# A change to a kernel

A Trainium2 kernel in raw Bass. Each change is traced through the code before it is run; then its result is given, and at the end why.

## The inputs

From the reference program:

~~~python
D_MODEL = 1024
BATCH = 1
SEQ = 512
DEPTH = 1
DEC_BATCH = 8
DEC_SEQ = 4
PAST_LEN = 4096
PAGE_SIZE = 128
CHUNK = 128
D_A = D_MODEL
H_A = 4
DH_A = D_A // H_A
D_RNN = D_MODEL
H_B = 8
BLK_B = D_RNN // H_B
CONV_W = 4
LRU_C = 8.0
N_GROUPS = 4
E_PER_GROUP = 8
N_EXPERTS = N_GROUPS * E_PER_GROUP
D_EXPERT = 256
TOP_K_INNER = 2
EPS = 1e-6
D_IN = 2 * D_A + D_RNN + 2 * D_MODEL
SPLITS = (D_A, 2 * D_A, 2 * D_A + D_RNN, 2 * D_A + D_RNN + D_MODEL)
kernel_name = 'hybrid_gmlp_rglru_hmoe_step'
_drawn_inputs = setup_inputs
def setup_inputs(seed: int = 0) -> dict:
    key = jax.random.key(seed)
    ks = jax.random.split(key, 32)
    f32 = jnp.float32
    nrm = lambda k, shape, scale: jax.random.normal(k, shape, f32) * scale
    a_c = jax.random.uniform(ks[10], (DEPTH, D_RNN), f32, 0.9, 0.999)
    a0 = a_c ** (1.0 / LRU_C)
    return {
        'x_prompt': nrm(ks[0], (BATCH, SEQ, D_MODEL), 1.0),
        'x_sample': nrm(ks[1], (DEC_BATCH, DEC_SEQ, D_MODEL), 1.0),
        'state_lru_h': nrm(ks[2], (DEPTH, DEC_BATCH, D_RNN), 0.5),
        'state_conv': nrm(ks[3], (DEPTH, DEC_BATCH, CONV_W - 1, D_RNN), 1.0),
        'norm1': 1.0 + nrm(ks[4], (DEPTH, D_MODEL), 0.05),
        'w_in': nrm(ks[5], (DEPTH, D_MODEL, D_IN), D_MODEL ** -0.5),
        'ln_g': 1.0 + nrm(ks[6], (DEPTH, D_A), 0.05),
        'ln_b': nrm(ks[7], (DEPTH, D_A), 0.05),
        'w_s': nrm(ks[8], (DEPTH, H_A, CHUNK, CHUNK), CHUNK ** -0.5),
        'b_s': 1.0 + nrm(ks[9], (DEPTH, H_A, CHUNK), 0.1),
        'conv_w': nrm(ks[11], (DEPTH, CONV_W, D_RNN), CONV_W ** -0.5),
        'conv_b': nrm(ks[12], (DEPTH, D_RNN), 0.02),
        'lru_lambda': jnp.log(a0) - jnp.log1p(-a0),
        'w_rg_a': nrm(ks[13], (DEPTH, H_B, BLK_B, BLK_B), BLK_B ** -0.5),
        'b_rg_a': nrm(ks[14], (DEPTH, H_B, BLK_B), 0.02),
        'w_rg_x': nrm(ks[15], (DEPTH, H_B, BLK_B, BLK_B), BLK_B ** -0.5),
        'b_rg_x': nrm(ks[16], (DEPTH, H_B, BLK_B), 0.02),
        'w_out': nrm(ks[17], (DEPTH, D_MODEL, D_MODEL), D_MODEL ** -0.5),
        'norm2': 1.0 + nrm(ks[18], (DEPTH, D_MODEL), 0.05),
        'w_route_group': nrm(ks[19], (DEPTH, D_MODEL, N_GROUPS), D_MODEL ** -0.5),
        'b_route_group': nrm(ks[20], (DEPTH, N_GROUPS), 0.01),
        'w_route_expert': nrm(ks[21], (DEPTH, D_MODEL, N_EXPERTS), D_MODEL ** -0.5),
        'b_route_expert': nrm(ks[22], (DEPTH, N_EXPERTS), 0.01),
        'w_gate': nrm(ks[23], (DEPTH, N_EXPERTS, D_MODEL, D_EXPERT), D_MODEL ** -0.5),
        'w_up': nrm(ks[24], (DEPTH, N_EXPERTS, D_MODEL, D_EXPERT), D_MODEL ** -0.5),
        'w_down': nrm(ks[25], (DEPTH, N_EXPERTS, D_EXPERT, D_MODEL), D_EXPERT ** -0.5),
        'norm_f': 1.0 + nrm(ks[26], (D_MODEL,), 0.05),
    }
def setup_inputs(seed=0):
    import zlib
    import numpy as np
    out = dict(_drawn_inputs(seed))
    spreads = {}
    factors = {'b_rg_a': 5.34, 'b_rg_x': 5.368, 'b_route_group': 8.0, 'b_route_expert': 3.867}
    for name, (base, spread) in spreads.items():
        noise = np.random.default_rng([zlib.crc32(name.encode()), seed]).standard_normal(out[name].shape)
        drawn = base * np.exp(spread * noise) if base else spread * noise
        out[name] = __import__('jax').numpy.asarray(drawn.astype(out[name].dtype))
    for name, factor in factors.items():
        out[name] = (out[name] * factor).astype(out[name].dtype)
    return out
~~~

## The kernel

This version passes the check below. Parts that the changes do not touch are left out, as marked.

~~~python
from contextlib import ExitStack
import concourse.bass as bass
from concourse import mybir
P = 128
D = 1024
KT = D // P
SEQ = 512
NT = SEQ // P
DB, DS = 8, 4
S = DB * DS
TA = SEQ + S
TILES = NT + 1
# ... lines 13 to 34 left out
RAW = 4
OUTC = 36
LENGTHS = (0, 1, 2, 3, NT)
READ = (1, 0, 2, NT - 1)
# ... lines 39 to 56 left out
        self.eng, self.sem, self.base, self.n = eng, sem, 0, 0
    def then(self, ins):
        self.n += 1
        ins.then_inc(self.sem, 1)
        self.eng.wait_ge(self.sem, self.base + self.n)
# ... lines 62 to 73 left out
def build(nc, x, wmix, wgate, chan, wst, bs, rows, wr, br, wmoe, y, vp, vs, st):
    xnd = nc.dram_tensor("xnd", (TA, D), F32, kind="Internal").ap()
    ytok = nc.dram_tensor("ytok", (2 * TA, D), F32, kind="Internal").ap()
    def at(name, offset, shape, dt=F32):
        return nc.alloc_sbuf_tensor_at(name, shape, dt, offset=BASE + offset)
    K = 1024
    BASE = -(-nc.sbuf_base // 64) * 64
    GU = KT * 512
    EW = GU + 2 * D
    wslot = [[at(f"wslot{q}{s}", (first + s * 24) * K, [P, EW]) for s in range(2)]
             for q, first in enumerate((0, 98, 48))]
    xh = at("xh", 48 * K, [P, KT, SEQ], F32R)
    xl = at("xl", 64 * K, [P, KT, SEQ], F32R)
    zT = at("zT", 80 * K, [P, KT, TA])
    R_V = 162 * K
    v = at("v", 0, [P, TILES, D])
    x1 = at("x1", R_V, [P, TILES, D])
    tw = TA * 4
    XRW = 3 + SEQ + DB * 7
    (XC, A, TR, TI, M, U, U1, GA) = [at(n, R_V + i * tw, [P, TA]) for i, n in
                                     enumerate(("xc", "a", "tr", "ti", "m", "u", "u1", "ga"))]
    XR = at("xr", R_V + 8 * tw, [P, XRW])
    R_M = 98 * K
    mh = at("mh", R_M, [P, KT, SEQ], F32R)
    ml = at("ml", R_M + 16 * K, [P, KT, SEQ], F32R)
# ... lines 99 to 105 stand in the diff
    R_W = 130 * K
    raw = at("raw", R_W, [P, RAW, KT, P])
    wh = at("wh", R_W + 16 * K, [P, 2, D], F32R)
    wl = at("wl", R_W + 24 * K, [P, 2, D], F32R)
    wh2 = at("wh2", 72 * K, [P, D], F32R)
    wl2 = at("wl2", 76 * K, [P, D], F32R)
    wv = at("wv", 20 * K, [P, 2, 2, D], F32R)
    R_T = R_W + 8 * K
    posh = at("posh", R_T, [P, 2, TILES, P], BF16)
    colh = at("colh", R_T + 2560, [P, 2, TILES, PAIRS], BF16)
    toks = at("toks", R_T + 2880, [P, 2, 2, TILES, 2, PAIRS], BF16)
    pick = at("pick", R_T + 4160, [P, 2, TILES, NE])
    rsk = at("rsk", R_T + 5440, [P, 3, 2, TILES, PAIRS], BF16)
    junk2 = at("junk2", 96 * K, [P, 512])
    yf = at("yf", 122 * K, [P, TILES, D])
    gy = at("gy", 48 * K, [P, 2, TILES, D])
    nf = at("nf", 88 * K, [P, D])
    junk3 = at("junk3", 92 * K, [P, D])
    R_E = R_W + 16 * K
    xg = at("xg", R_E, [P, D])
    xgT = at("xgT", R_E + 4 * K, [P, KT, P])
    yo = at("yo", R_E + 8 * K, [P, D])
    hs = at("hs", R_E + 12 * K, [P, FE])
    hm = at("hm", R_E + 13 * K, [P, FE])
    hT = at("hT", R_E + 14 * K, [P, 2, P])
    at7, at1 = at("at7", 182 * K, [P, 7, 512]), at("at1", 96 * K, [P, 512])
    AHEAD = [at7[:, n, :] for n in range(7)] + [at1[:]]
    top = [196 * K]
# ... lines 134 to 141 left out
    ident = small("ident", [P, P])
    ones = small("ones", [P, P], F32)
# ... lines 144 to 151 left out
    xs = small("xs", [P, KT, S])
# ... lines 153 to 156 left out
    csp = small("csp", [P, KT, 2])
    hb = small("hb", [P, KT, 2])
    hln = small("hln", [P, KT, 2])
    t8 = small("t8", [P, 5, KT])
    top[0] = max(top[0], late + 8 * K)
# ... lines 162 to 184 left out
    rstd = small("rstd", [P, TILES])
# ... lines 186 to 207 left out
    cnt17 = small("cnt17", [1, EXTRA])
    rsp = small("rsp", [P, 3, TILES], BF16)
    rsr = small("rsr", [P, TILES])
    rt = small("rt", [P, PAIRS])
    rtx = small("rtx", [P, XC_])
    idx = small("idx", [P, 2, PAIRS], U32)
    idxx = small("idxx", [P, 2, XC_], U32)
    colg = small("colg", [P, 1], U32)
    coly = small("coly", [P, 1], U32)
    nxi = small("nxi", [1, 1 + EXTRA], I32)
    warm = small("warm", [P, 1])
    turn = small("turn", [P, 4])
    eps = small("eps", [P, 1])
    dgs = at("dgs", upper_at, [S, 2, S])
    WH, WL = (wh[:, 0, :], wh[:, 1, :], wh2[:]), (wl[:, 0, :], wl[:, 1, :], wl2[:])
    VH, VL = (wh[:, 0, :], wh[:, 1, :], wv[:, 0, 0, :], wv[:, 1, 0, :]), (wl[:, 0, :], wl[:, 1, :], wv[:, 0, 1, :], wv[:, 1, 1, :])
    assert BASE + top[0] <= nc.sbuf_usable_end, top[0] / K
    with ExitStack() as ctx:
        ps = ctx.enter_context(nc.psum_tensor("ps", [P, 8, 512], F32))
        def sem(name):
# ... lines 228 to 233 stand in the diff
        ahead_in = sem("ahead_in")
        last_in = [sem("last_in0"), sem("last_in1")]
        last_gu_in = [sem("last_gu_in0"), sem("last_gu_in1")]
        gw_in = sem("gw_in")
        xres_in = [sem("xres_in_a"), sem("xres_in_b")]
        bd_in = sem("bd_in")
        masks = sem("masks")
        xn_stored = sem("xn_stored")
        xg_in = sem("xg_in")
        y_out = sem("y_out")
        back_in = [[sem(f"back_in{n}_{k}") for k in range(2)] for n in range(NT)]
        rs_mm = sem("rs_mm")
        bt_ready = sem("bt_ready")
        vo_ready = sem("vo_ready")
        v_stored = sem("v_stored")
        done_out = sem("done_out")
        held = sem("held")
        act_s = sem("act_s")
        dve_s = sem("dve_s")
        pool_s = sem("pool_s")
# ... lines 254 to 260 left out
        xs_ready = sem("xs_ready")
        hi_ready = sem("hi_ready")
        lo_ready = sem("lo_ready")
        unit_done = sem("unit_done")
        vsum = sem("vsum")
        vfold = sem("vfold")
        v_gelu = sem("v_gelu")
# ... lines 268 to 271 left out
        sproj_sb = sem("sproj_sb")
# ... lines 273 to 304 left out
        ex_out = sem("ex_out")
# ... lines 306 to 343 left out
        fin_ready = sem("fin_ready")
        so_ready = sem("so_ready")
        block = ctx.enter_context(nc.Block())
        def rowsof(t):
            return S if t == NT else P
        xp_tiles = [x[t * P:t * P + rowsof(t), :] for t in range(TILES)]
        y_tiles = [y[t * P:t * P + rowsof(t), :] for t in range(TILES)]
        NCONST = 16 * 8
        def v_banks(half):
            return ([0, 1, 2, 3], 4, 6) if half == 0 else ([5, 7, 0, 1], 2, 3)
        O_BANKS = ((0, 1), (2, 5))
        O_ROWS = (6, 7)
        def unit_at(n):
            half, u = ORDER_A[n - O_FIRST] if n < O_FIRST + UNITS_O else divmod(n - O_FIRST - UNITS_O, 4)
            return O_FIRST + ORDER_A.index((half, u))
        TB = (5, 7, 6, 5, 7, 6, 5, 7)
        PARTS = ((0, GU // 2), (GU // 2, GU), (GU, EW))
        LAST_GU = ((GU // 2, 3 * GU // 4), (3 * GU // 4, GU))
        LAST_DOWN = ((GU, GU + D), (GU + D, EW))
        ZB = (4, 5, 2, 3)
        LAST_BANK = (4, 2, 6)
# ... lines 365 to 370 stand in the diff
            return (n - O_FIRST) % 3
        def row(t, m):
            return t.rearrange("p (a n) -> p a n", a=1).broadcast_to([P, m, t.shape[1]])
        def lg_at(p):
            return ps[0:rowsof(TILE_AT[p]), LGB[p], p * NL:(p + 1) * NL]
        @block.sync
        def _(sp_):
            e = sp_
            def tile_in(t):
                e.dma_start(xt[0:rowsof(t), t, :], xp_tiles[t]).then_inc(x_in[t], 16)
# ... lines 381 to 387 stand in the diff
            e.dma_start(ch[:], chan).then_inc(const_in, 16)
            e.dma_start(lng[:], rows[0:1, :].broadcast_to([P, D])).then_inc(const_in, 16)
            e.dma_start(lnb[:], rows[1:2, :].broadcast_to([P, D])).then_inc(const_in, 16)
            e.dma_start(wsT[:], wst).then_inc(const_in, 16)
            e.dma_start(bsh[:], bs.broadcast_to([P, HEADS * P]).rearrange("p (h t) -> p h t", h=HEADS)).then_inc(const_in, 16)
            e.dma_start(wrt[:], wr).then_inc(const_in, 16)
            e.dma_start(brt[:], br.broadcast_to([P, NL])).then_inc(const_in, 16)
            e.wait_ge(masks, 1)
            for b in range(DB):
                e.dma_start(bdiag[4 * b:4 * b + 4, :, 4 * b:4 * b + 4],
                            wst[0:4, :, 0:4]).then_inc(bd_in, 16)
            for n in range(4, 12):
                e.wait_ge(lo_ready, n - 3)
                e.wait_ge(rows_mm, (n - 4) // 2 + 1)
                e.dma_start(raw[:, n % RAW, :, :], wmix[n]).then_inc(raw_in[n % RAW], 16)
            def expert(q, s, n):
                for part in range(3):
                    expert_part(q, s, n, part)
            def expert_part(q, s, n, part):
                lo, hi = PARTS[part]
# ... lines 408 to 424 left out
            def step_in(n):
                e.wait_ge(lo_ready, n - 3)
                if n < O_FIRST + UNITS_O + RAW:
                    e.wait_ge(rows_mm, UNITS_V // 2 + (1, 1, 2, 3, 2, 3, 4, 4)[n - O_FIRST - RAW])
                e.dma_start(raw[:, n % RAW, :, :], wmix[unit_at(n)]).then_inc(raw_in[n % RAW], 16)
# ... lines 430 to 455 left out
            e.wait_ge(unit_done, STEPS)
# ... lines 457 to 520 left out
            e.dma_start(nf[:], rows[2:3, :].broadcast_to([P, D])).then_inc(const_in, 16)
# ... lines 522 to 537 left out
        def _(g):
            own = Steps(g, pool_s)
            g.memset(bdiag[:], 0.0).then_inc(masks, 1)
            own.then(g.memset(ident[:], 0.0))
            g.affine_select(out=ident[:], in_=ident[:], compare_op=ALU.not_equal, fill=1.0, base=0,
                            pattern=[[-1, P]], channel_multiplier=1).then_inc(masks, 1)
# ... lines 544 to 549 left out
            i.then_inc(masks, 1)
            g.memset(ones[:], 1.0).then_inc(masks, 1)
            own.then(g.memset(upper[:], 1.0))
            g.affine_select(out=upper[:], in_=upper[:], compare_op=ALU.is_gt, fill=0.0, base=0,
                            pattern=[[1, P]], channel_multiplier=-1).then_inc(masks, 1)
            g.wait_ge(const_in, NCONST - 16)
            g.affine_select(out=wsT[:], in_=wsT[:], compare_op=ALU.is_ge, fill=0.0, base=0,
                            pattern=[[0, HEADS], [1, P]], channel_multiplier=-1).then_inc(masks, 1)
            g.wait_ge(bd_in, 16 * DB)
            g.affine_select(out=bdiag[:], in_=bdiag[:], compare_op=ALU.is_ge, fill=0.0, base=0,
                            pattern=[[0, HEADS], [1, S]], channel_multiplier=-1).then_inc(masks, 1)
# ... lines 561 to 563 left out
            g.memset(cum[:, 0, :].rearrange("p (e a) -> p e a", a=2)[:, :, 1:2], ODD / P).then_inc(masks, 1)
# ... lines 565 to 571 left out
            g.wait_ge(unit_done, STEPS)
# ... lines 573 to 611 left out
                scatter(idx, slice(n, n + 1), n + 1)
            with g.Fori(0, nx + (TAIL - 2)) as m:
                g.wait_ge(xgT_mm, FIRST + m + (HEAD + 2))
                g.sem_inc(held, 1)
                gather(idxx, bass.ds(m + 2, 1), m + (HEAD + 2))
                scatter(idxx, bass.ds(m, 1), m + (HEAD + 1))
            g.wait_ge(yo_sb, FIRST + nx + (PAIRS - 1))
            g.sem_inc(held, 1)
            scatter_at(idx[:, 1, PAIRS - 2:PAIRS - 1])
        @block.scalar
        def _(a):
            own = Steps(a, act_s)
            for first_one in (sproj_sb, xr_ev, u_ev, ga_ev, gates_ev, yo_sb, hT_sb):
                a.sem_inc(first_one, FIRST)
            def split_hi(n, slot, hslot, count):
                a.wait_ge(raw_in[slot], count)
                a.activation(WH[hslot], raw[:, slot, :, :].rearrange("p k c -> p (k c)"),
                             ACT.Copy).then_inc(hi_ready, 1)
            def v_hi(n):
                a.wait_ge(raw_in[n % RAW], 16 * (n // RAW + 1))
                if n >= 4:
# ... lines 633 to 638 stand in the diff
                for b in range(2):
                    a.wait_ge(xT_ready, 2 * t + b + 1)
                    a.activation(xh[:, 4 * b:4 * b + 4, t * P:(t + 1) * P],
                                 ps[:, TB[2 * t + b], :].rearrange("p (k c) -> p k c", k=4), ACT.Copy).then_inc(xh_ready, 1)
            def x_squares(t):
                r = rowsof(t)
                a.wait_ge(x_in[t], 16)
                a.activation(junk[0:r, :], xt[0:r, t, :], ACT.Square, accum_out=ss[0:r, t:t + 1]).then_inc(sq_ready, 1)
            def x_root(t):
                r = rowsof(t)
                a.wait_ge(sq_ready, 2 * t + 1)
                a.activation(rstd[0:r, t:t + 1], ss[0:r, t:t + 1], ACT.Sqrt, scale=1.0 / D, bias=eps[0:r, :]).then_inc(sq_ready, 1)
            x_squares(0)
            x_root(0)
            v_hi(0)
            x_hi(0)
            x_squares(1)
            x_root(1)
            v_hi(1)
            x_squares(2)
# ... lines 659 to 669 left out
            a.activation(t8[:, 1, :], t8[:, 0, :], ACT.Exp, scale=-1.0).then_inc(ex_out, 1)
            def v_rows_out(half, tiles):
                c = slice(half * 512, half * 512 + 512)
                for t in tiles:
                    a.activation(v[:, t, c], ps[:, v_banks(half)[0][t], :], ACT.Gelu_apprx_tanh).then_inc(v_gelu, 1)
            for n in range(4, 7):
                v_hi(n)
            a.wait_ge(unit_done, 4)
            v_rows_out(0, range(2))
            a.activation(sp[:], ps[:, v_banks(0)[1], :], ACT.Copy).then_inc(vsum, 1)
# ... lines 680 to 682 left out
            a.activation(v[0:S, NT, 0:512], ps[0:S, v_banks(0)[2], :], ACT.Gelu_apprx_tanh).then_inc(v_gelu, 1)
            a.wait_ge(unit_done, 6)
            split_hi(None, 0, 0, 48)
            split_hi(None, 1, 1, 48)
            a.wait_ge(unit_done, 8)
            a.activation(sp[:], ps[:, v_banks(1)[1], :], ACT.Copy).then_inc(vsum, 1)
            v_rows_out(1, range(NT))
            a.wait_ge(vfold, 2)
            a.activation(v[0:S, NT, 512:1024], ps[0:S, v_banks(1)[2], :], ACT.Gelu_apprx_tanh).then_inc(v_gelu, 1)
            a.wait_ge(ms_ready, 1)
            a.activation(rstd[:], ss[:], ACT.Sqrt).then_inc(sq_ready, 1)
            with a.Fori(0, KT) as j:
# ... lines 695 to 700 left out
                a.wait_ge(unit_done, j * 4 + 9)
# ... lines 702 to 709 left out
                a.wait_ge(unit_done, j * 4 + 10)
# ... lines 711 to 716 left out
                a.wait_ge(unit_done, j * 4 + 11)
# ... lines 718 to 728 left out
                cp, cn = csp[:, bass.ds(j, 1), 0], csp[:, bass.ds(j, 1), 1]
# ... lines 730 to 734 left out
                a.wait_ge(unit_done, j * 4 + 12)
# ... lines 736 to 753 left out
            for m in range(2 * UNITS_O):
                n = O_FIRST + m
                a.wait_ge(unit_done, n)
# ... lines 757 to 764 left out
                if n + 2 < STEPS:
                    split_hi(None, (n + 2) % RAW, split_at(n + 2), 16 * ((n + 2) // RAW + 1))
# ... lines 767 to 777 left out
                if m == 9:
# ... lines 779 to 781 left out
                    a.activation(rstd[:, 0:3], ss[:, 0:3], ACT.Sqrt).then_inc(n2_rt, 1)
# ... lines 783 to 792 left out
            a.activation(rstd[:, 3:5], ss[:, 3:5], ACT.Sqrt).then_inc(n2_rt, 1)
# ... lines 794 to 797 left out
            a.activation(r4[:], r4[:], ACT.Exp).then_inc(ex_out, 1)
            a.wait_ge(ex_in, 3)
            a.activation(r1[:, 3, :], r1[:, 2, :], ACT.Exp).then_inc(ex_out, 1)
            def expert_pass(G, scale):
                a.activation(warm[:], ones[:, 0:1], ACT.Silu)
# ... lines 803 to 818 left out
            a.activation(warm[:], ones[:, 0:1], ACT.Sqrt)
            a.dma_start(st, so[:]).then_inc(done_out, 16)
            for n, t in enumerate(LENGTHS):
# ... lines 822 to 834 left out
                a.activation(rstd[0:r, t:t + 1], ss[0:r, t:t + 1], ACT.Sqrt, scale=1.0 / D, bias=eps[0:r, :]).then_inc(fin_sq, 1)
        @block.vector
        def _(d):
            own = Steps(d, dve_s)
            for first_one in (conv_done, ya_done, merged, xgT_sb, hm_ready):
                d.sem_inc(first_one, FIRST)
            def split_lo(hslot, slot, count):
                d.wait_ge(hi_ready, count)
                d.tensor_tensor(WL[hslot], raw[:, slot, :, :].rearrange("p k c -> p (k c)"),
                                WH[hslot].bitcast(F32), ALU.subtract).then_inc(lo_ready, 1)
            d.memset(eps[:], EPS)
            d.memset(ss[:], float(D)).then_inc(ss_ready, 1)
            def v_lo(n):
                d.wait_ge(hi_ready, n + 1)
                d.tensor_tensor(VL[n % 4], raw[:, n % RAW, :, :].rearrange("p k c -> p (k c)"),
                                VH[n % 4].bitcast(F32), ALU.subtract).then_inc(lo_ready, 1)
            def x_lo(t):
                for b in range(2):
                    d.wait_ge(xh_ready, 2 * t + b + 1)
                    part = slice(4 * b, 4 * b + 4), slice(t * P, t * P + P)
                    d.tensor_tensor(xl[:, part[0], part[1]], ps[:, TB[2 * t + b], :].rearrange("p (k c) -> p k c", k=4),
                                    xh[:, part[0], part[1]].bitcast(F32), ALU.subtract).then_inc(xl_ready, 1)
            for t in range(TILES):
                r = rowsof(t)
# ... lines 859 to 866 stand in the diff
                    x_lo(t)
            d.wait_ge(xT_ready, 2 * NT + 1)
            d.tensor_copy(xs[:].rearrange("p k s -> p (k s)"), ps[:, 3, 0:KT * S]).then_inc(xs_ready, 1)
            d.wait_ge(const_in, NCONST - 16)
            own.then(d.tensor_scalar(hb[:], ch[:, :, C_BA:C_BA + 2], 0.5, None, ALU.mult))
            own.then(d.tensor_scalar(bsh[:], bsh[:], 0.5, None, ALU.mult))
# ... lines 873 to 893 stand in the diff
                d.scalar_tensor_tensor(out=bterm[:, j, :], in0=ps[:, 7, h * P:(h + 1) * P], scalar=hln[:, j, 1:2],
# ... lines 895 to 900 stand in the diff
                own.then(d.tensor_scalar(iota[:], iota[:], -1.0, None, ALU.add))
                d.tensor_scalar(caps[:], iota[:, 1:MAXCHUNK], float(CAP), None, ALU.mult)
                block = iota[:].rearrange("p (b r) -> p b r", r=32)[:, :, 0:8]
                place = slots[:].rearrange("p (b e w) -> p b e w", b=4, e=8)
                for w in range(0, 4, 2):
                    d.tensor_scalar(place[:, :, :, w], block, float(8 * w), None, ALU.add)
                    own.then(d.tensor_scalar(turn[:], block[:, :, 0], 2.0, float(8 * w + 15), ALU.mult, ALU.add))
                    own.then(d.scalar_tensor_tensor(out=place[:, :, :, w + 1], in0=block, scalar=-1.0,
                                                    in1=bc(turn[:], 8), op0=ALU.mult, op1=ALU.add))
                own.then(d.tensor_scalar(slots[:, CAP:P], slots[:, CAP:P], ODD - CAP, None, ALU.add))
                own.then(d.reduce_sum(r1[:, 7, 0:1], upper[:], axis=AX))
                for y_ in range(2):
                    for s in range(2):
                        for p in range(TILES):
                            d.tensor_scalar(tokv[:, y_, s, p:p + 1], r1[:, 7, 0:1], 1.0,
                                            NOWHERE - (P - 1) - TILE_AT[p] * P - y_ * s * TA, ALU.mult, ALU.add)
                d.tensor_tensor(halves2[:], ident[:, 0:NL], ident[:, CAP:CAP + NL], ALU.add)
                own.then(d.memset(mcnt[:], 0.0))
                d.tensor_copy(onesb[:], ones[:])
                own.then(d.tensor_copy(upperb[:], upper[:]))
                tv = tokv[:].rearrange("p y s t -> p (y s t)")
                hi_ = tokc[:, 0].rearrange("p y s t -> p (y s t)")
                own.then(d.tensor_copy(hi_, tv))
                own.then(d.tensor_tensor(tokc[:, 1].rearrange("p y s t -> p (y s t)"), tv, hi_, ALU.subtract))
                own.then(d.tensor_tensor(wrt[:], wrt[:], ch[:, :, C_G2:C_G2 + 1].broadcast_to([P, KT, NL]), ALU.mult))
                d.memset(ssa[:], float(D) / 2).then_inc(so_ready, 1)
            own.then(d.memset(bnag[:], 1.0))
            for n in range(4, UNITS_V):
                v_lo(n)
            for t in range(TILES):
                d.wait_ge(v_gelu, t + 1)
                own.then(d.bn_stats(bnst[0:rowsof(t), t, 0, :], v[0:rowsof(t), t, 0:512]))
# ... lines 933 to 938 stand in the diff
                own.then(d.bn_stats(bnst[0:r, t, 1, :], v[0:r, t, 512:1024]))
                i = d.bn_aggr(bnag[0:r, t, :], bnst[0:r, t, :, :])
            own.then(i)
            d.tensor_scalar(ss[:], bnag[:, :, 1], EPS, None, ALU.add).then_inc(ms_ready, 1)
            d.wait_ge(sq_ready, 2 * TILES + 1)
            own.then(d.reciprocal(rstd[:], rstd[:]))
            for t in range(TILES):
                r = rowsof(t)
                d.tensor_scalar(v[0:r, t, :], v[0:r, t, :], bnag[0:r, t, 0:1], rstd[0:r, t:t + 1],
                                ALU.subtract, ALU.mult).then_inc(v_ready, 1)
            split_lo(0, 2, UNITS_V + 3)
            own.then(d.memset(XR[:, 0:3], 0.0))
            xrs = XR[:, 3 + SEQ:XRW].rearrange("p (b s) -> p b s", b=DB)
            smp = lambda t: t[:, SEQ:TA].rearrange("p (b s) -> p b s", b=DB)
            def early_lo(n):
                split_lo(split_at(n), n % RAW, n + 1)
            def convolution(j):
                col = lambda c, n=1: ch[:, bass.ds(j, 1), c:c + n].rearrange("p a c -> p (a c)")
                d.wait_ge(gates_mm, FIRST + j)
                own.then(d.tensor_copy(xrs[:, :, 0:3], col(C_ST, 24).rearrange("p (b s) -> p b s", b=DB)))
# ... lines 959 to 1020 left out
            d.wait_ge(bt_ready, KT)
            for j in range(KT):
                d.wait_ge(z_mm, j + 1)
                d.scalar_tensor_tensor(
                    out=zT[:, j, 0:SEQ].rearrange("p (c t) -> p c t", c=NT),
                    in0=ps[:, ZB[j % 4], :].rearrange("p (c t) -> p c t", c=NT), scalar=hln[:, j, 0:1],
                    in1=bterm[:, j:j + 1, :].broadcast_to([P, NT, P]), op0=ALU.mult, op1=ALU.add).then_inc(z_ready, 1)
            for j in range(KT):
                d.wait_ge(z_mm, KT + 1)
                d.scalar_tensor_tensor(
                    out=zT[:, j, SEQ:TA].rearrange("p (b s) -> p b s", b=DB),
                    in0=ps[:, ZB[0], j * S:(j + 1) * S].rearrange("p (b s) -> p b s", b=DB), scalar=hln[:, j, 0:1],
                    in1=bterm[:, j:j + 1, 0:DS].broadcast_to([P, DB, DS]), op0=ALU.mult, op1=ALU.add).then_inc(z_ready, 1)
# ... lines 1034 to 1059 left out
            def bc2(t, n):
                return t.rearrange("p s (t a) -> p s t a", a=1).broadcast_to([P, t.shape[1], t.shape[2], n])
# ... lines 1062 to 1069 left out
            def route_groups(a, b):
                for p in range(a, b):
                    r = rowsof(TILE_AT[p])
                    i = d.scalar_tensor_tensor(out=lg[0:r, p, :], in0=lg_at(p), scalar=rstd[0:r, p:p + 1], in1=brt[0:r, :],
# ... lines 1074 to 1077 left out
                own.then(d.scalar_tensor_tensor(
                    out=lg[:, a:b, NG:NL].rearrange("p t (g e) -> p t g e", e=EG),
                    in0=oh[:, a:b, :].rearrange("p t (g o) -> p t g o", o=1).broadcast_to([P, b - a, NG, EG]), scalar=-MASKED,
# ... lines 1081 to 1108 left out
            def rstd_parts(a, b):
                own.then(d.tensor_copy(rsp[:, 0, a:b], rstd[:, a:b]))
                own.then(d.tensor_tensor(rsr[:, a:b], rstd[:, a:b], rsp[:, 0, a:b], ALU.subtract))
                own.then(d.tensor_copy(rsp[:, 1, a:b], rsr[:, a:b]))
                own.then(d.tensor_tensor(rsp[:, 2, a:b], rsr[:, a:b], rsp[:, 1, a:b], ALU.subtract))
            def rstd_columns(a, b):
                for part in range(3):
                    d.tensor_tensor(rsk[:, part, :, a:b, :], colh[:, :, a:b, :],
                                    rsp[:, part, a:b].rearrange("p (s t c) -> p s t c", s=1, c=1).broadcast_to([P, 2, b - a, PAIRS]),
# ... lines 1118 to 1128 left out
            for m in range(2 * UNITS_O):
                n = O_FIRST + m
                if m == 5:
                    d.wait_ge(unit_done, n)
# ... lines 1133 to 1135 left out
                if m == 8:
                    d.wait_ge(unit_done, n)
# ... lines 1138 to 1147 left out
                if m == 12:
                    d.wait_ge(unit_done, n)
# ... lines 1150 to 1152 left out
                if m < 2 * UNITS_O - 2 and n + 2 not in EARLY:
                    split_lo(split_at(n + 2), (n + 2) % RAW, n + 3)
# ... lines 1155 to 1162 left out
                if m == 10:
                    d.wait_ge(n2_rt, 1)
                    d.reciprocal(rstd[:, 0:3], rstd[:, 0:3]).then_inc(n2_ms, 1)
# ... lines 1166 to 1179 left out
            d.wait_ge(unit_done, STEPS)
# ... lines 1181 to 1191 left out
            d.reciprocal(rstd[:, 3:5], rstd[:, 3:5]).then_inc(n2_ms, 1)
# ... lines 1193 to 1211 left out
            d.wait_ge(ex_out, 3)
            own.then(d.reduce_sum(r1[:, 1, :], r4[:], axis=AX))
            own.then(d.reciprocal(r1[:, 5, :], r1[:, 1, :]))
            own.then(d.tensor_scalar(r1[:, 6, :], r1[:, 3, :], 1.0, None, ALU.add))
            own.then(d.reciprocal(r1[:, 6, :], r1[:, 6, :]))
            own.then(d.tensor_tensor(gate[:, 0, :], r1[:, 6, :], r1[:, 5, :], ALU.mult))
            own.then(d.tensor_tensor(gate[:, 1, :], gate[:, 0, :], r1[:, 3, :], ALU.mult))
            for s in range(2):
                d.tensor_scalar(dgs[:, s, :], ident[0:S, 0:S], gate[0:S, s, POS[NT]:POS[NT] + 1], None, ALU.mult).then_inc(dgs_ready, 1)
            nck = MAXCHUNK - 1
            def extra_counts():
# ... lines 1223 to 1225 left out
                own.then(d.tensor_tensor_scan(xcnt[:, 1, :], ones[:, 0:NE], xcnt[:, 0, :], 0.0, ALU.mult, ALU.add))
                own.then(d.tensor_tensor(xcnt[:, 2, :], xcnt[:, 1, :], xcnt[:, 0, :], ALU.subtract))
                own.then(d.tensor_copy(nxi[0:1, 0:1], xcnt[0:1, 1, NE - 1:NE]))
                own.then(d.tensor_tensor(key17[0:1], xcnt[0:1, 1:2, :].broadcast_to([1, EXTRA, NE]),
                                         iota[0:1, 0:EXTRA].rearrange("p (m a) -> p m a", a=1).broadcast_to([1, EXTRA, NE]), ALU.is_le))
                own.then(d.reduce_sum(cnt17[0:1, :], key17[0:1], axis=AX))
                d.tensor_copy(nxi[0:1, 1:1 + EXTRA], cnt17[0:1, :]).then_inc(nx_ready, 1)
            def extra_slots():
# ... lines 1234 to 1249 left out
                for part in range(3):
                    d.tensor_tensor(rskx[:, part].rearrange("p (s t) c -> p s t c", s=2), colhx[:].rearrange("p (s t) c -> p s t c", s=2),
                                    rsp[:, part, :].rearrange("p (s t c) -> p s t c", s=1, c=1).broadcast_to([P, 2, TILES, EXTRA]),
# ... lines 1253 to 1258 left out
            def rows_bank(b):
                k = slice(b * 4, b * 4 + 4)
                return d.tensor_tensor(xgT[:, k, :], ps[:, b, :].rearrange("p (k c) -> p k c", c=P),
                                       ch[:, k, C_G2:C_G2 + 1].broadcast_to([P, 4, P]), ALU.mult)
# ... lines 1263 to 1293 left out
            def last_gates():
# ... lines 1295 to 1297 left out
                for s in range(2):
                    d.tensor_scalar(dgt[:, s, :], ident[:], gate[:, s, POS[PE_TILE]:POS[PE_TILE] + 1], None, ALU.mult)
                d.tensor_copy(stk[0:S, :], dgs[:, 0, :])
                d.tensor_copy(stk[2 * S:3 * S, :], ident[2 * S:3 * S, 2 * S:3 * S])
# ... lines 1302 to 1328 left out
            def final(t, rows_):
                r = rowsof(t)
                d.wait_ge(fin_sq, LENGTHS.index(t) + 1)
                own.then(d.reciprocal(rstd[0:r, t:t + 1], rstd[0:r, t:t + 1]))
                d.scalar_tensor_tensor(out=yf[0:r, t, :], in0=rows_, scalar=rstd[0:r, t:t + 1], in1=nf[0:r, :],
# ... lines 1334 to 1348 left out
        def _(pe):
            for first_one in (sproj_T, gates_mm, xgT_mm):
                pe.sem_inc(first_one, FIRST)
            def keep_warm(n, bank, of):
                for _ in range(n):
                    pe.matmul(ps[:, bank, :], of[:], row(of[:], 4), start=True, stop=True)
# ... lines 1355 to 1358 left out
            def sample_rows(slots_, u, sbank, sts):
                for q in range(4):
                    k = 2 * u - 2 + q
                    from_ = raw[:, slots_[q // 2], :, :].rearrange("p k c -> p (k c)")
                    i = pe.matmul(ps[S * q:S * q + S, sbank, :], sts[:, k, :], from_[:, q % 2 * 512:q % 2 * 512 + 512],
                                  start=k < 4, stop=k >= 4, tile_position=(0, S * q), skip_group_check=True)
                i.then_inc(rows_mm, 1)
            def v_tile(half, u, t):
                n = half * 4 + u
                for kk in range(2):
                    k = 2 * u + kk
                    c = slice(kk * 512, kk * 512 + 512)
                    tok = slice(t * P, t * P + P)
                    last = product(ps[:, v_banks(half)[0][t], :], xh[:, k, tok], xl[:, k, tok], VH[n % 4][:, c], VL[n % 4][:, c],
                                   k == 0, k == KT - 1)
                return last
            def fold_rows(bank, count):
                pe.wait_ge(vsum, count)
                pe.matmul(ps[0:S, bank, :], fold[:], sp[:], start=True, stop=True).then_inc(vfold, 1)
            def xT(t):
                pe.wait_ge(xn_ready, t + 1)
                if t == NT:
                    for k in range(KT):
                        i = pe.transpose(ps[:, 3, k * S:(k + 1) * S], xt[0:S, NT, k * P:(k + 1) * P], ident[0:S, 0:S])
                    i.then_inc(xT_ready, 1)
                    return
                for b in range(2):
                    if 2 * t + b >= 3:
                        pe.wait_ge(xl_ready, 2 * t + b - 2)
                    for k in range(4):
                        i = pe.transpose(ps[:, TB[2 * t + b], k * P:(k + 1) * P],
                                         xt[:, t, (4 * b + k) * P:(4 * b + k + 1) * P], ident[:])
                    i.then_inc(xT_ready, 1)
            def weights_of(n):
                pe.wait_ge(hi_ready, n + 1)
                pe.wait_ge(lo_ready, n + 1)
# ... lines 1395 to 1401 stand in the diff
            v_tile(0, 0, 0)
            xT(1)
            weights_of(1)
            v_tile(0, 1, 0)
            tokens_of(1)
            v_tile(0, 0, 1)
            xT(2)
            v_tile(0, 1, 1)
            weights_of(2)
            v_tile(0, 2, 0)
            v_tile(0, 2, 1)
            tokens_of(2)
            v_tile(0, 0, 2)
            xT(3)
            v_tile(0, 1, 2)
            v_tile(0, 2, 2)
            weights_of(3)
            v_tile(0, 3, 0)
# ... lines 1420 to 1450 stand in the diff
                pe.wait_ge(v_ready, 1 + TILES)
                for c8 in range(KT):
                    if c8 >= 4:
                        pe.wait_ge(z_ready, c8 - 3)
                    for c in range(NT):
                        i = pe.matmul(ps[:, ZB[c8 % 4], c * P:(c + 1) * P], v[:, c, c8 * P:(c8 + 1) * P], wsT[:, c8 // 2, :],
                                      start=True, stop=True)
                    i.then_inc(z_mm, 1)
                pe.wait_ge(z_ready, 5)
                for c8 in range(KT):
                    i = pe.matmul(ps[:, ZB[0], c8 * S:(c8 + 1) * S], v[0:S, NT, c8 * P:(c8 + 1) * P], bdiag[:, c8 // 2, :],
                                  start=True, stop=True)
                i.then_inc(z_mm, 1)
                pe.wait_ge(z_ready, KT)
            def channel_tile(j, z_here):
# ... lines 1466 to 1476 stand in the diff
                    if z_here and p < 2:
                        pe.wait_ge(v_gelu, 2 * TILES - 2 + p)
                    if freed is not None:
                        pe.wait_ge(freed, FIRST + j * 2)
                    else:
                        pe.wait_ge(merged, FIRST + j)
                    for k in range(KT):
                        c = slice(k * P, k * P + P)
                        i = product(ps[:, p, :], wh[:, p % 2, c], wl[:, p % 2, c], xh[:, k, :], xl[:, k, :], k == 0, k == KT - 1)
                    i.then_inc(unit_done, 1)
                    if p == 1 and z_here:
                        z_mixing()
                    if p == 0:
                        pe.wait_ge(sproj_sb, FIRST + j + 1)
                        pe.wait_ge(gates_ev, FIRST + j * 4)
                        for u in range(4):
                            i = pe.matmul(ps[:, 7, u * S:(u + 1) * S], sp[:, u * P:(u + 1) * P], fold[:], start=True, stop=True)
                        i.then_inc(sproj_T, 1)
                    if p == 2:
                        pe.wait_ge(conv_done, FIRST + j + 1)
# ... lines 1497 to 1507 left out
            def o_unit(n, group, half, u, before):
# ... lines 1509 to 1511 left out
                if group == 0 and u % 2:
                    other = O_FIRST + ORDER_A.index((half, u - 1))
                    sample_rows((other % RAW, n % RAW), u, O_ROWS[half], ms)
# ... lines 1515 to 1523 left out
                last.then_inc(unit_done, 1)
# ... lines 1525 to 1538 left out
            def x1T(bank, where):
                for i, (t, k) in enumerate(where):
                    l = pe.transpose(ps[:, bank, i * P:(i + 1) * P], x1[:, t, k * P:(k + 1) * P], ident[:])
# ... lines 1542 to 1554 left out
            for m in range(UNITS_O):
                o_unit(O_FIRST + m, 0, *ORDER_A[m], a_before)
                if m == 5:
                    fold_rows(4, 3)
# ... lines 1559 to 1563 left out
            for m in range(UNITS_O, 2 * UNITS_O):
                o_unit(O_FIRST + m, 1, m // 4 % 2, m % 4, b_before)
                if m == 8:
# ... lines 1567 to 1570 left out
                    fold_rows(4, 4)
                    x1T(7, both((0, 1), (6, 7)))
                if m == 9:
                    pe.wait_ge(x1_ready, 6)
                    for k in range(KT):
                        l = pe.transpose(ps[:, 4, k * S:(k + 1) * S], x1[0:S, NT, k * P:(k + 1) * P], ident[0:S, 0:S])
# ... lines 1577 to 1607 left out
            rank_terms(RKB[GROUP_B], *GROUP_B, cum[:, 3:4, :].broadcast_to([P, 2, NE]), onesb, True, False)
# ... lines 1609 to 1611 left out
            keep_warm(4, TOTB, ones)
# ... lines 1613 to 1632 left out
            keep_warm(1, TOTB, ones)
# ... lines 1634 to 1644 left out
            keep_warm(2, WARMB, ones)
# ... lines 1646 to 1659 left out
            def transposes(G):
                pe.wait_ge(xg_in, G * 16 + 16)
                pe.wait_ge(xgT_sb, FIRST + G)
                for c in range(KT):
                    l = pe.transpose(ps[:, c // 4, (c % 4) * P:(c % 4 + 1) * P], xg[:, c * P:(c + 1) * P], ident[:])
# ... lines 1665 to 1681 left out
            def pair(G, q, weights_in, next_rows, first_in=None, first_at=None):
# ... lines 1683 to 1707 left out
                else:
                    tile_half(0, ident[:], x1[:, PE_TILE, 0:512], True, False)
                pe.wait_ge(hm_ready, FIRST + G + 1)
                pe.wait_ge(hT_sb, FIRST + G)
                for f in range(2):
                    l = pe.transpose(ps[:, 3, f * P:(f + 1) * P], hm[:, f * P:(f + 1) * P], ident[:])
# ... lines 1714 to 1745 left out
            for s in range(2):
                for t in range(NT):
                    pe.transpose(ps[:, 4 + s, t * P:(t + 1) * P], gate[:, s, POS[t]:POS[t] + 1].broadcast_to([P, P]), ident[:])
                l = pe.transpose(ps[:, 3, (8 + s) * S:(9 + s) * S], gate[0:S, s, POS[NT]:POS[NT] + 1].broadcast_to([S, P]), ident[0:S, 0:S])
# ... lines 1750 to 1756 left out
            last_terms(0, ident[:], x1[:, 0, :], True, False)
# ... lines 1758 to 1761 left out
            tile_half(1, ident[:], x1[:, PE_TILE, 512:1024], True, False)
# ... lines 1763 to 1776 left out
_INS = ["x", "wmix", "wgate", "chan", "wst", "bs", "rows", "wr", "br", "wmoe"]
_OUTS = [("y", (TA, D)), ("vp", (P, D)), ("vs", (S, D)), ("st", (P, KT, OUTC))]
def lay_out(np, i):
# ... lines 1780 to 1797 left out
    rows = np.stack([f("ln_g")[0], f("ln_b")[0], f("norm_f"), f("norm1")[0]])
# ... lines 1799 to 1803 left out
    return dict(x=x, wmix=wmix, wgate=wgate, chan=chan, wst=wst, bs=bs, rows=rows, wr=wr, br=br, wmoe=wmoe)
# ... lines 1805 to 1824 left out
~~~

## The check

Each version is built for the chip and then run in the instruction-level simulator with its race detector on. The run must end, and the outputs must be finite and agree with the reference within bounds. A version can fail by a data race, a semaphore race, a deadlock, NaN or inf, wrong values, a read of memory that it has not written, or a refusal by the build. The simulator fills memory that was never written with NaN and refuses most reads of bytes that still belong to an earlier tile.

## Change 1, to the kernel above

~~~diff
--- before.py
+++ after.py
@@ -99,7 +99,7 @@
     xt = at("xt", R_M, [P, TILES, D])
     lng = at("lng", R_M + 20 * K, [P, D])
     lnb = at("lnb", R_M + 24 * K, [P, D])
-    g1r = at("g1r", 80 * K, [P, D])
+    g1r = at("g1r", 80 * K, [1, D])
     junk = at("junk", R_M + 28 * K, [P, D])
     bterm = at("bterm", R_M + 28 * K, [P, KT, P])
     vo = at("vo", R_M, [P, 2, D])
@@ -228,6 +228,7 @@
             return ctx.enter_context(nc.semaphore(name))
         x_in = [sem(f"x_in{t}") for t in range(TILES)]
         g1_in = sem("g1_in")
+        g1_mm = sem("g1_mm")
         const_in = sem("const_in")
         raw_in = [sem(f"raw_in{s}") for s in range(RAW)]
         part_in = [[[sem(f"part{n}_in{q}{s}") for s in range(2)] for q in range(3)] for n in range(3)]
@@ -365,6 +366,7 @@
         SAMPLE_BANK = 2
         PE_TILE, PE_BANK = NT - 1, 0
         LGB, TABB, TOTB, WARMB = (3, 3, 3, 3, 1), 0, 5, 2
+        G1_BANK = 3
         RKB = {GROUP_A: 7, GROUP_B: 2}
         LT_BANK = {GROUP_A: 7, GROUP_B: 0}
         def split_at(n):
@@ -381,7 +383,6 @@
             def unit_in(n):
                 e.dma_start(raw[:, n, :, :], wmix[n]).then_inc(raw_in[n], 16)
             tile_in(0)
-            e.dma_start(g1r[:], rows[3:4, :].broadcast_to([P, D])).then_inc(g1_in, 16)
             for n in range(4):
                 unit_in(n)
                 tile_in(n + 1)
@@ -633,6 +634,7 @@
                     a.wait_ge(unit_done, n - 3)
                 a.activation(VH[n % 4], raw[:, n % RAW, :, :].rearrange("p k c -> p (k c)"),
                              ACT.Copy).then_inc(hi_ready, 1)
+            a.dma_start(g1r[:], rows[3:4, :]).then_inc(g1_in, 16)
             a.wait_ge(ss_ready, 1)
             own.then(a.activation(rstd[:], ss[:], ACT.Sqrt))
             def x_hi(t):
@@ -859,8 +861,9 @@
                 d.wait_ge(sq_ready, 2 * t + 2)
                 own.then(d.reciprocal(rstd[0:r, t:t + 1], rstd[0:r, t:t + 1]))
                 if t == 0:
-                    d.wait_ge(g1_in, 16)
-                d.scalar_tensor_tensor(out=xt[0:r, t, :], in0=xt[0:r, t, :], scalar=rstd[0:r, t:t + 1], in1=g1r[0:r, :],
+                    d.wait_ge(g1_mm, 1)
+                d.scalar_tensor_tensor(out=xt[0:r, t, :], in0=xt[0:r, t, :], scalar=rstd[0:r, t:t + 1],
+                                       in1=ps[0:r, G1_BANK:G1_BANK + 2, :].rearrange("p b c -> p (b c)"),
                                        op0=ALU.mult, op1=ALU.mult).then_inc(xn_ready, 1)
                 if t < NT:
                     v_lo(t)
@@ -873,21 +876,6 @@
             own.then(d.tensor_scalar(hln[:], ch[:, :, C_LG:C_LG + 2], 0.5, None, ALU.mult))
             lam = ch[:, :, C_LAM]
             d.scalar_tensor_tensor(out=t8[:, 0, :], in0=lam, scalar=-1.0, in1=lam, op0=ALU.mult, op1=ALU.max).then_inc(v_ready, 1)
-            d.wait_ge(ex_out, 1)
-            own.then(d.tensor_scalar(t8[:, 2, :], t8[:, 1, :], 2.0, None, ALU.add))
-            own.then(d.reciprocal(t8[:, 2, :], t8[:, 2, :]))
-            own.then(d.tensor_tensor(t8[:, 1, :], t8[:, 1, :], t8[:, 2, :], ALU.mult))
-            own.then(d.tensor_tensor(t8[:, 2, :], t8[:, 1, :], t8[:, 1, :], ALU.mult))
-            own.then(d.tensor_scalar(t8[:, 3, :], t8[:, 2, :], 1.0 / 17, 1.0 / 15, ALU.mult, ALU.add))
-            for n in (13, 11, 9, 7, 5, 3, 1):
-                own.then(d.tensor_tensor(t8[:, 3, :], t8[:, 3, :], t8[:, 2, :], ALU.mult))
-                own.then(d.tensor_scalar(t8[:, 3, :], t8[:, 3, :], 1.0 / n, None, ALU.add))
-            own.then(d.tensor_tensor(t8[:, 3, :], t8[:, 3, :], t8[:, 1, :], ALU.mult))
-            own.then(d.tensor_scalar(t8[:, 4, :], lam, -1.0, 0.0, ALU.mult, ALU.max))
-            own.then(d.scalar_tensor_tensor(out=t8[:, 3, :], in0=t8[:, 3, :], scalar=2.0, in1=t8[:, 4, :],
-                                            op0=ALU.mult, op1=ALU.add))
-            own.then(d.tensor_scalar(csp[:, :, 0], t8[:, 3, :], -4.0, None, ALU.mult))
-            own.then(d.tensor_scalar(csp[:, :, 1], t8[:, 3, :], 4.0, None, ALU.mult))
             d.wait_ge(rs_mm, 1)
             for j in range(KT):
                 h = j // 2
@@ -895,6 +883,22 @@
                                        in1=bsh[:, h, :], op0=ALU.mult, op1=ALU.add).then_inc(bt_ready, 1)
             def bc(t, n):
                 return t.rearrange("p (t a) -> p t a", a=1).broadcast_to([P, t.shape[1], n])
+            def softplus():
+                d.wait_ge(ex_out, 1)
+                own.then(d.tensor_scalar(t8[:, 2, :], t8[:, 1, :], 2.0, None, ALU.add))
+                own.then(d.reciprocal(t8[:, 2, :], t8[:, 2, :]))
+                own.then(d.tensor_tensor(t8[:, 1, :], t8[:, 1, :], t8[:, 2, :], ALU.mult))
+                own.then(d.tensor_tensor(t8[:, 2, :], t8[:, 1, :], t8[:, 1, :], ALU.mult))
+                own.then(d.tensor_scalar(t8[:, 3, :], t8[:, 2, :], 1.0 / 17, 1.0 / 15, ALU.mult, ALU.add))
+                for n in (13, 11, 9, 7, 5, 3, 1):
+                    own.then(d.tensor_tensor(t8[:, 3, :], t8[:, 3, :], t8[:, 2, :], ALU.mult))
+                    own.then(d.tensor_scalar(t8[:, 3, :], t8[:, 3, :], 1.0 / n, None, ALU.add))
+                own.then(d.tensor_tensor(t8[:, 3, :], t8[:, 3, :], t8[:, 1, :], ALU.mult))
+                own.then(d.tensor_scalar(t8[:, 4, :], lam, -1.0, 0.0, ALU.mult, ALU.max))
+                own.then(d.scalar_tensor_tensor(out=t8[:, 3, :], in0=t8[:, 3, :], scalar=2.0, in1=t8[:, 4, :],
+                                                op0=ALU.mult, op1=ALU.add))
+                own.then(d.tensor_scalar(csp[:, :, 0], t8[:, 3, :], -4.0, None, ALU.mult))
+                own.then(d.tensor_scalar(csp[:, :, 1], t8[:, 3, :], 4.0, None, ALU.mult))
             def router_constants():
                 d.wait_ge(masks, 8)
                 own.then(d.tensor_tensor_scan(iota[:], ones[:], ones[:], 0.0, ALU.mult, ALU.add))
@@ -933,6 +937,7 @@
             router_constants()
             split_lo(0, 0, UNITS_V + 1)
             split_lo(1, 1, UNITS_V + 2)
+            softplus()
             for t in range(TILES):
                 r = rowsof(t)
                 d.wait_ge(v_gelu, TILES + t + 1)
@@ -1395,7 +1400,12 @@
             def tokens_of(t):
                 pe.wait_ge(xl_ready, 2 * t + 2)
             pe.wait_ge(masks, 2)
-            keep_warm(4, WARMB, ident)
+            keep_warm(1, WARMB, ident)
+            pe.wait_ge(masks, 4)
+            pe.wait_ge(g1_in, 16)
+            for h in range(2):
+                i = pe.matmul(ps[:, G1_BANK + h, :], ones[0:1, :], g1r[:, h * 512:h * 512 + 512], start=True, stop=True)
+            i.then_inc(g1_mm, 1)
             xT(0)
             weights_of(0)
             tokens_of(0)
@@ -1420,31 +1430,38 @@
             v_tile(0, 3, 1)
             xT(NT)
             v_tile(0, 3, 2)
+            pe.wait_ge(xs_ready, 1)
+            for u in (1, 3):
+                sample_rows((u - 1, u), u, v_banks(0)[1], xs)
             tokens_of(3)
             pe.wait_ge(masks, 6)
             pe.matmul(ps[:, 7, :], ones[:], wsT[:].rearrange("p h t -> p (h t)"), start=True, stop=True).then_inc(rs_mm, 1)
-            pe.wait_ge(xs_ready, 1)
-            for u in (1, 3):
-                sample_rows((u - 1, u), u, v_banks(0)[1], xs)
             for u in range(4):
                 v_tile(0, u, 3).then_inc(unit_done, 1)
-            for u in range(4):
+            weights_of(4)
+            v_tile(1, 0, 0)
+            pe.wait_ge(bt_ready, KT)
+            v_tile(1, 0, 1)
+            weights_of(5)
+            v_tile(1, 1, 0)
+            v_tile(1, 1, 1)
+            pe.wait_ge(v_gelu, 1)
+            v_tile(1, 0, 2)
+            pe.wait_ge(v_gelu, 2)
+            v_tile(1, 0, 3).then_inc(unit_done, 1)
+            pe.wait_ge(v_gelu, 3)
+            fold_rows(v_banks(0)[2], 1)
+            sample_rows((4 % RAW, 5 % RAW), 1, v_banks(1)[1], xs)
+            v_tile(1, 1, 2)
+            v_tile(1, 1, 3).then_inc(unit_done, 1)
+            for u in (2, 3):
                 n = UNITS_V // 2 + u
                 weights_of(n)
-                if u % 2:
+                if u == 3:
                     sample_rows(((n - 1) % RAW, n % RAW), u, v_banks(1)[1], xs)
                 for t in range(NT):
-                    if u == 0 and t == 1:
-                        pe.wait_ge(bt_ready, KT)
-                    if u == 0 and t >= 2:
-                        pe.wait_ge(v_gelu, t - 1)
                     last = v_tile(1, u, t)
                 last.then_inc(unit_done, 1)
-                if u == 0:
-                    pe.wait_ge(v_gelu, 3)
-                    fold_rows(v_banks(0)[2], 1)
-            pe.wait_ge(v_gelu, 4)
-            fold_rows(v_banks(1)[2], 2)
             def z_mixing():
                 pe.wait_ge(masks, 7)
                 pe.wait_ge(v_gelu, 2 * TILES)
@@ -1466,11 +1483,16 @@
                 for s in range(RAW):
                     pe.wait_ge(raw_in[s], j * 16 + 48)
                 pe.wait_ge(sproj_sb, FIRST + j)
+                if z_here:
+                    pe.wait_ge(v_gelu, TILES)
                 for k in range(KT):
                     q = k % 4
                     i = pe.matmul(ps[S * q:S * q + S, 6, :].rearrange("p (u c) -> p u c", u=4), xs[:, k, :], raw[:, :, k, :],
                                   start=k < 4, stop=k >= 4, tile_position=(0, S * q), skip_group_check=True)
                 i.then_inc(sproj, 1)
+                if z_here:
+                    pe.wait_ge(v_gelu, 4)
+                    fold_rows(v_banks(1)[2], 2)
                 for p, freed in enumerate((xr_ev, u_ev, ga_ev, None)):
                     pe.wait_ge(hi_ready, j * 4 + (UNITS_V + p + 1))
                     pe.wait_ge(lo_ready, j * 4 + (UNITS_V + p + 1))
~~~

### Trace

1. The hunks in order.
 - `g1r` shrinks from `[P, D]` to `[1, D]` at 80K.
 - New semaphore `g1_mm`.
 - New constant `G1_BANK = 3`, so PSUM banks 3 and 4.
 - The broadcast DMA leaves the sync queue. A one-row DMA is put on the scalar queue, still adding 16 to `g1_in`.
 - The vector normalise of `xt` waits `g1_mm` and takes `in1` from banks 3 and 4.
 - The `t8`/`csp` chain becomes `softplus()`, called after `split_lo(1, 1, ...)`.
 - TensorE: one warm-up set instead of four, waits on `masks` 4 and `g1_in`, two matmuls into banks 3 and 4.
 - `sample_rows` of half 0 moves before `tokens_of(3)`.
 - Half 1 is unrolled and reordered (banks 5, 7, 0, 1, 2, 6).
 - `fold_rows(v_banks(1)[2], 2)` moves into `channel_tile`, with a new wait `v_gelu` >= `TILES`.

2. `g1r`: who writes it before the read? `a.dma_start(g1r[:], rows[3:4, :])` has `[1, 1024]` on both sides, and row 3 of `rows` is `norm1`. TensorE holds `pe.wait_ge(g1_in, 16)`, the full increment, and this semaphore has no other printed increment. The bytes at 80K are the start of `zT`, first written after `z_mm`, long after the matmul in TensorE order. `xl`, `wh2` and `wl2` end at 80K. Closed.

3. `ones`: does `masks` >= 4 cover it? GpSimd increments are `bdiag` memset 1, `ident` 2, `i.then_inc(masks, 1)` 3, `ones` 4, `upper` 5, `wsT` 6, `bdiag` select 7, `cum` 8. The other waits agree: 6 before `wsT` is multiplied, 7 before `bdiag`, 8 in `router_constants`. Nothing printed before the fourth waits on another engine; the first `const_in` wait comes after `upper`. Lines 544 to 548 are not shown, but the counts 6, 7 and 8 pin the one increment there.

4. Are the two matmuls legal? `lhsT` is `ones[0:1, :]`, [1, 128]; `rhs` is `g1r` [1, 512]; the output is [128, 512] fp32, exactly one bank each for h = 0 and 1. Both operands are F32 and start at partition 0. The product is 1.0 times the norm value on every partition, so all 128 rows carry the row that the DMA used to broadcast. `i.then_inc(g1_mm, 1)` rides on the second matmul; the Trainium skill's TensorE page says matmuls complete in program order, so it covers both.

5. The normalise: `in0` and `out` are SBUF, `in1` is `ps[0:r, 3:5, :]` flattened to 1024 contiguous fp32. That is one PSUM tensor input, which the skill's PSUM page permits to VectorE, and reading several banks in one instruction is permitted on trn2. At t = 4, r = 32 and the shapes agree at [32, 1024].

6. Does anything write banks 3 or 4 while VectorE still reads them through t = 4? TensorE up to that point: warm-up in bank 2, `xT(0..3)` in banks 5, 7, 6, `v_tile(0, u, 0..2)` in banks 0 to 2. The first writer of bank 3 is `xT(NT)`, after `pe.wait_ge(xn_ready, 5)`, which is the fifth normalise. Bank 4 is next written by the half-0 `sample_rows`, later still. No collision.

7. Start-up cycle? VectorE at t = 0 waits `g1_mm`; TensorE waits `masks` 4 and `g1_in`. ScalarE issues that DMA before `a.wait_ge(ss_ready, 1)`. None of these needs `xn_ready`. Closed by that placement.

8. Half-0 `sample_rows` now runs after `pe.wait_ge(xs_ready, 1)`, before `rs_mm`. VectorE makes `xs` after `xT_ready` 9, the increment of `xT(NT)`, already issued. The raw slots 0 to 3 were loaded before `hi_ready` 4, waited in `weights_of(3)`. `rows_mm` reaches 1 and 2 as sync needs for n = 4 to 7. The bank 7 matmul still follows `tokens_of(3)`, so `TB[7]` has been read.

9. Half 1 by hand. `weights_of(4)` needs `hi_ready` 5 and `lo_ready` 5: `unit_done` 1 is given by `v_tile(0, 0, 3)`, and raw 4 needs `rows_mm` 1. Bank 5 is free by `tokens_of(3)`; bank 7 by `bt_ready` KT. `weights_of(5)` needs `unit_done` 2 and raw 5, which also needs only `rows_mm` 1; VectorE reaches `v_lo(5)` after `bt_ready` without waiting for half 1. Then `v_gelu` 1 frees bank 0 and `v_gelu` 2 frees bank 1.

10. Does the interleave break sums or counts? Unit 4 starts each bank (k = 0) before unit 5 adds to it: bank 5 (1,0,0) then (1,1,0); bank 7, bank 0 and bank 1 likewise. `unit_done` 5 sits on `v_tile(1, 0, 3)`, the last product of unit 4, and 6 on `v_tile(1, 1, 3)`, the last of unit 5. ScalarE's `a.wait_ge(unit_done, 6)` before it rewrites `WH[0]` and `WH[1]` therefore still covers both units' `VH` reads.

11. `sample_rows((0, 1), 1, 2, xs)` writes bank 2 after the `v_gelu` 3 wait. ScalarE lines 680 to 682 are left out; with `v_rows_out(0, range(2))` giving 1 and 2, the third gelu is expected to be tile 2, which sits in bank 2. The old order put this write behind the same wait. `rows_mm` 3 then lets n = 8 and 9 load, and u = 3 gives 4. Between the two row sets, no other matmul touches bank 2.

12. The second fold is moved: can `sp` or bank 6 be overwritten early? `sproj` writes bank 6, whose half-0 tail gelu is the fifth `v_gelu`; the added `pe.wait_ge(v_gelu, TILES)` orders it. The second fold waits `vsum` 2 and `v_gelu` 4 and writes bank 3. ScalarE puts the next data into `sp` only inside its `Fori`, after `a.wait_ge(vfold, 2)`. So the fold reads the right `sp`.

13. Cycle at that spot? `raw_in` 48 needs `rows_mm` 4 and `lo_ready` 8, both met by the end of half 1. `v_gelu` 5 needs only `vfold` 1. The fold precedes the waits for `v_gelu` 8 and 9, and `vsum` 2 needs `unit_done` 8 plus raw 8 and 9. Bank 2 is next written in `z_mixing`, after `v_gelu` 10 and after the `vsum` 2 wait. No cycle.

14. `softplus()`: `lam` is assigned before the call, and `ex_out` 1 follows the early `v_ready` increment on `t8[:, 0, :]`. ScalarE reads `csp` only in the `Fori`, behind `a.wait_ge(ms_ready, 1)`; VectorE raises `ms_ready` after the chain, every step of which `own.then` waits out. The removed block's one wait, `ex_out`, moved with it, and `hln` was waited out separately before `bterm`.

15. No fault was found. The riskiest new access is the VectorE read of banks 3 and 4, closed by `pe.wait_ge(xn_ready, t + 1)` in `xT(NT)`; next is the late fold's `sp`, closed by the `vfold` 2 wait. The remaining doubt lies in ScalarE lines 680 to 682. The forecast is a pass.

Verdict before the run: it passes the check (chance of passing: 89 in 100).

### Result

The version passed the check.

## Why change 1 passed

A near version failed with a data race:

~~~text
PsumBankConflict: PSUM bank conflict (core 0): PE WRITE(ps) and the earlier Activation READ(ps) both use PSUM bank 6, partitions 0-31, and nothing orders them: the earlier instruction is Activation instruction #35 and engine PE is only synchronized with Activation instructions through #34.
Prior Instruction I-991 : ACT Activation wait:S[vfold]>=1 out=[dt.float32@v_58_set+4096:[[5120, 32], [1, 512]]] in=[dt.float32@ps_set+3072:[[4096, 32], [1, 512]], 0, 1, 0] func=ActivationFunctionType.Gelu_apprx_tanh  update:S[v_gelu]++1
[cut]
~~~

From that version to this one:

~~~diff
--- before.py
+++ after.py
@@ -1484,4 +1484,6 @@
                     pe.wait_ge(raw_in[s], j * 16 + 48)
                 pe.wait_ge(sproj_sb, FIRST + j)
+                if z_here:
+                    pe.wait_ge(v_gelu, TILES)
                 for k in range(KT):
                     q = k % 4
~~~

The most fragile place is bank 6 at the start of `channel_tile`. ScalarE's gelu of `v[0:S, NT, 0:512]` reads it on partitions 0-31, and the `sproj` matmuls write it.

Before the change, `fold_rows(v_banks(1)[2], 2)` stood ahead of `channel_tile`. Its `pe.wait_ge(vsum, count)` with count 2 kept them apart: the second `vsum` copy follows that gelu on the ScalarE queue, which the Trainium skill's PSUM page calls strict FIFO. The change moves the fold behind the `sproj` matmuls, so that order goes. The new `pe.wait_ge(v_gelu, TILES)` restores it, since the fifth `v_gelu` is this gelu's own increment.

The near version lacks just that wait. Its message names I-991, a gelu that waits `vfold` 1, reads bank 6 on 32 partitions and raises `v_gelu`, with PE synchronised only through the Activation instruction before it. The PE writer's entry is cut; it is likely the `sproj` matmul. The deciding rule, in the message and on the PSUM page alike, is that two engines must not use one bank on the same quadrant unordered.

On a chip. No chip run of this version is shown, and a pass in the simulator leaves that open.

The trace in hindsight. Step 12 decided it: it tied the added wait to bank 6, though it did not say that the moved fold's `vsum` 2 wait had given this order before. Step 13's "`v_gelu` 5 needs only `vfold` 1" is false: the same ScalarE stream first passes `a.wait_ge(unit_done, 4)`, and the `raw_in` waits of `v_hi`. Those are met before `channel_tile`, so the absence of a cycle stands. Three details are also wrong, without effect on the forecast: in step 2 `wh2` ends at 76K, not 80K; in step 3 the left-out lines are 544 to 549; and in step 9 raw 5 needs `lo_ready` 2 as well as `rows_mm` 1, which is met by then. Step 11's third gelu and step 15's doubt rested on left-out ScalarE lines, as did the claims in steps 12 and 14 about `sp` and `csp` inside the `Fori`; the pass settles these for the simulator.

To carry over. When a helper that carries its own wait is moved later on one engine, check what else that wait ordered in between, bank by bank in PSUM, and that a new wait counts up to the last reader.
